# A change to a kernel

A Trainium2 kernel in Tile. Each change is traced through the code before it is run; then its result is given, and at the end why.

## The inputs

From the reference program:

~~~python
D_MODEL = 1024
BATCH = 1
SEQ = 256
DEPTH = 1
HEAD_DIM = 64
N_HEADS_MOBA = 8
N_HEADS_SB = 8
MOBA_WIDTH = N_HEADS_MOBA * HEAD_DIM
SB_WIDTH = N_HEADS_SB * HEAD_DIM
N_BRANCHES = 2
IN_WIDTH = 3 * MOBA_WIDTH + 3 * SB_WIDTH + N_BRANCHES * D_MODEL
MOBA_BLOCK = 256
MOBA_TOPK = 3
MOBA_Q_CHUNK = 16
SB_Q_BLOCK = 128
D_FF = 2816
CONV_WIDTH = 3
REL_BUCKETS = 32
REL_MAX_DIST = 128
NORM_EPS = 1e-6
NEG_INF = -1e30
DEPTH_2 = 2
GRID_W = 64
CTX_LEN = 256
EPS = 1e-6
A_WIDTH = D_MODEL // 2
A_CONV_W = 31
B_GROUPS = 4
B_WIDTH = D_MODEL // 2
B_GROUP_DIM = B_WIDTH // B_GROUPS
C_WIDTH = D_MODEL // 2
C_CONV_W = 3
N_Q_HEADS = (D_MODEL // 2) // HEAD_DIM
N_KV_HEADS = max(N_Q_HEADS // 4, 1)
Q_GROUP = N_Q_HEADS // N_KV_HEADS
ATT_WIDTH = N_Q_HEADS * HEAD_DIM
KV_WIDTH = N_KV_HEADS * HEAD_DIM
WINDOW = 128
BLOCK = 128
ROPE_BASE = 10000.0
NEG_INF_2 = -1e30
EVEN_IN = 3 * A_WIDTH + 2 * B_WIDTH
EVEN_MIX = A_WIDTH + B_WIDTH
ODD_MIX = C_WIDTH + ATT_WIDTH
def setup_inputs(seed=0):
    out = dict(first_inputs(seed))
    for name, value in second_inputs(seed + 1).items():
        if name != "x":
            out[name + "_2"] = value
    return out
def setup_inputs(seed=0):
    import zlib
    import numpy as np
    out = dict(_drawn_inputs(seed))
    spreads = {}
    factors = {'b_conv': 4.628,
     'ctx_2': 16.248,
     'c_ctx_2': 7.575,
     'e_norm_2': 8.0,
     'e_b_mod_2': 5.238,
     'e_a_conv_b_2': 8.0,
     'e_a_ln_g_2': 8.0,
     'e_a_ln_b_2': 8.0,
     'e_a_pw_b_2': 8.0,
     'o_norm_2': 7.673,
     'o_b_mod_2': 3.637,
     'o_sink_2': 8.0,
     'final_norm_2': 8.43}
    for name, (base, spread) in spreads.items():
        noise = np.random.default_rng([zlib.crc32(name.encode()), seed]).standard_normal(out[name].shape)
        drawn = base * np.exp(spread * noise) if base else spread * noise
        out[name] = __import__('jax').numpy.asarray(drawn.astype(out[name].dtype))
    for name, factor in factors.items():
        out[name] = (out[name] * factor).astype(out[name].dtype)
    return out
~~~

## The kernel

This version passes the check below. Parts that the changes do not touch are left out, as marked.

~~~python
import math
from contextlib import ExitStack
import numpy as np
import concourse.bass as bass
import concourse.tile as tile
from concourse import mybir
from concourse._compat import with_exitstack
F = mybir.dt.float32
R = mybir.dt.float32r
AF = mybir.ActivationFunctionType
ALU = mybir.AluOpType
PSUM = bass.MemoryType.PSUM
# ... lines 13 to 15 left out
DFF = 2816
NEG = -1e30
EPS = 1e-6
# ... lines 19 to 23 left out
def shape_constants():
    f = np.float32
    p = np.arange(128)
    eye = np.eye(128, dtype=f)
# ... lines 28 to 63 left out
class Parts:
    def __init__(self, hi, lo, per):
        self.hi, self.lo, self.per = hi, lo, per
    def h(self, k):
        return self.hi[k // self.per][:, k % self.per]
    def l(self, k):
        return self.lo[k // self.per][:, k % self.per]
    def hs(self, k, n):
        return self.hi[k // self.per][:, k % self.per : k % self.per + n]
    def ls(self, k, n):
        return self.lo[k // self.per][:, k % self.per : k % self.per + n]
@with_exitstack
def whole(ctx: ExitStack, tc: tile.TileContext, I, out):
    nc = tc.nc
    V, S, PE, G, Q = nc.vector, nc.scalar, nc.tensor, nc.gpsimd, nc.sync
    cp = ctx.enter_context(tc.tile_pool(name="cp", bufs=1))
    wp = ctx.enter_context(tc.tile_pool(name="wp", bufs=4))
    bp = ctx.enter_context(tc.tile_pool(name="bp", bufs=BIG))
    tp = ctx.enter_context(tc.tile_pool(name="tp", bufs=6))
    up = ctx.enter_context(tc.tile_pool(name="up", bufs=2))
    sp = ctx.enter_context(tc.tile_pool(name="sp", bufs=8))
    mm = ctx.enter_context(tc.tile_pool(name="mm", bufs=3, space=PSUM))
    at = ctx.enter_context(tc.tile_pool(name="at", bufs=4, space=PSUM))
    sm = ctx.enter_context(tc.tile_pool(name="sm", bufs=1, space=PSUM))
    dp = ctx.enter_context(tc.tile_pool(name="dp", bufs=1, space=DRAM))
    uid = [0]
    def nm(s):
        uid[0] += 1
        return f"{s}_{uid[0]}"
    def big(shape, dt=F, s="b"):
        return bp.tile(shape, dt, tag="b4", name=nm(s))
    def tmp(shape, dt=F, s="t"):
# ... lines 96 to 101 stand in the diff
        return mm.tile([128, 512], F, tag="mm", name=nm(s))
    def abank(s="pa"):
        return at.tile([128, 512], F, tag="at", name=nm(s))
    def two(ap):
# ... lines 106 to 110 left out
    def vrows(tl, specs, key, q=None):
        r = 0
        for name, ap in specs:
            n = ap.shape[0]
            (q or G).dma_start(tl[r : r + n, :], ap)
# ... lines 116 to 118 left out
    def vtrans(key, tl, n):
        ps = abank()
        PE.transpose(ps[:, :n], tl[:n, :], eye[:n, :n])
        o = cp.tile([128, n], F, tag=f"vT{key}", name=f"vT{key}")
        V.tensor_copy(o, ps[:, :n])
        vT[key] = o
    def col(name, i, n=1):
        k, r = pos[name]
        return vT[k][:, r + i : r + i + n]
    k0 = cp.tile([128, 260], F, tag="k0", name="k0")
    eye, sel, ones = k0[:, 0:128], k0[:, 128:132], k0[:, 132:260]
    c_rows = tmp([8, 128], s="cr")
    Q.dma_start(c_rows, r128(I["c"][0]))
    Q.dma_start(k0, I["k_0"])
    def tokens(src, s):
        t = [big([128, D], s=s) for _ in range(2)]
# ... lines 135 to 137 left out
    x_in = tokens(I["x"], "xin")
    def load(src, nk, ncol):
        raw = wp.tile([128, 2048], F, tag="raw", name=nm("raw"))
# ... lines 141 to 143 left out
    def split(v, k, c):
        h = wp.tile([128, k, c], R, tag="wh", name=nm("wh"))
        l = wp.tile([128, k, c], R, tag="wl", name=nm("wl"))
        S.copy(h, v)
        V.tensor_tensor(l, v, h.bitcast(F), op=ALU.subtract)
        return h, l
    def split_to(src, hv, lv):
        S.copy(hv, src)
        V.tensor_tensor(lv, src, hv.bitcast(F), op=ALU.subtract)
    def parts(k, s):
        nt = -(-k // 4)
        return Parts([big([128, 4, 256], R, s + "h") for _ in range(nt)],
                     [big([128, 4, 256], R, s + "l") for _ in range(nt)], 4)
    cz1 = cp.tile([128, 8, 32], F, tag="cz1", name="cz1")
    cz2 = cp.tile([128, 8, 32], F, tag="cz2", name="cz2")
    G.memset(cz1, 0.0)
    G.memset(cz2, 0.0)
    nhalf = cp.tile([128, 4], F, tag="nhalf", name="nhalf")
    G.memset(nhalf, -0.5)
    def silu_cols(cols_ap, n, dsts):
        th = small(n, "th")
        S.activation(th, cols_ap, AF.Tanh, scale=0.5)
        V.scalar_tensor_tensor(th, th, 1.0, cols_ap, op0=ALU.add, op1=ALU.mult)
        for i, d in enumerate(dsts):
            V.tensor_scalar(d, th[:, 8 * i : 8 * i + 8], 0.5, None, op0=ALU.mult)
    ps = abank()
# ... lines 170 to 175 stand in the diff
            PE.matmul(ps[:, 2 * j : 2 * j + 2], ms[:, 128 * j : 128 * j + 128], sel[:, 0:2],
                      start=j == 0, stop=True, skip_group_check=True)
        return ps[:, 0 : 2 * n].rearrange("p (j s) -> p j s", s=2)
    def mod_done(dst, cps, kind, bname, g, i0, n):
        bc = col(bname, i0, n)
        if kind == "sc":
            V.scalar_tensor_tensor(dst, cps, 1.0, bc, op0=ALU.add, op1=ALU.add)
            V.tensor_tensor(dst, dst, col(g, i0 % 8, n), op=ALU.mult)
        else:
            V.tensor_tensor(dst, cps, bc, op=ALU.add)
            if kind == "half":
                V.tensor_scalar(dst, dst, 0.5, None, op0=ALU.mult)
    def mod_vec(w, cz, off, b, kind, g, outs):
        ts = [cp.tile([128, 8], F, tag=nm("mc"), name=nm("mc")) for _ in outs]
        for half in range(2):
            o0 = off + 512 * half
            ps = sm.tile([128, 512], F, tag="sm", name=nm("psm"))
            for c in range(2):
                raw = load(w[512 * c : 512 * c + 512, o0 : o0 + 512], 4, 512)
                for q in range(4):
                    PE.matmul(ps[32 * q : 32 * q + 32, :], cz[:, 4 * c + q, :], raw[:, q, :],
                              start=c == 0, stop=c == 1, tile_position=(0, 32 * q))
                if c == 0:
# ... lines 199 to 210 stand in the diff
        yield from mod_vec(we, cz2, 0, "e_b", "sh", None, ["sh_e", "sh_ec"])
        yield from mod_vec(we, cz2, 1024, "e_b", "sc", "e_norm", ["sc_e", "sc_ec"])
        yield from mod_vec(wa, cz1, 2048, "b_ada", "half", None, ["gt_m"])
        yield from mod_vec(wa, cz1, 3072, "b_ada", "sh", None, ["sh_f"])
        yield from mod_vec(wa, cz1, 4096, "b_ada", "sc", "g_ffn", ["sc_f"])
        yield from mod_vec(wa, cz1, 5120, "b_ada", "gt", None, ["gt_f"])
        yield from mod_vec(wo, cz2, 0, "o_b", "sh", None, ["sh_o", "sh_oc"])
        yield from mod_vec(wo, cz2, 1024, "o_b", "sc", "o_norm", ["sc_o", "sc_oc"])
        yield from mod_vec(we, cz2, 2048, "e_b", "half", None, ["gt_e", "gt_ec"])
        yield from mod_vec(wo, cz2, 2048, "o_b", "half", None, ["gt_o"])
    fl = fillers()
    done = [0]
    def fill(n, limit=99):
# ... lines 224 to 234 stand in the diff
            for j in range(2):
                for a in range(2):
                    k = 2 * k2 + j
                    PE.transpose(ps[:, 256 * j + 128 * a : 256 * j + 128 * a + 128],
                                 xin[a][:, 128 * k : 128 * k + 128], eye)
            if k2 % 2:
                S.copy(xT[:, 2 * k2 : 2 * k2 + 2, :], two(ps))
            else:
                V.tensor_copy(xT[:, 2 * k2 : 2 * k2 + 2, :], two(ps))
    def rstd_tokens(xin):
        ss = small(2, "ss")
        for a in range(2):
            junk = big([128, D], s="junk")
            S.activation(junk, xin[a], AF.Square, accum_out=ss[:, a : a + 1])
        V.tensor_scalar(ss, ss, 1.0 / D, EPS, op0=ALU.mult, op1=ALU.add)
        r = small(2, "rstd")
        G.tensor_tensor(r, ss, nhalf[:, 0:2], op=ALU.pow)
        return r
    class Sums:
        def __init__(self, n, m=1):
# ... lines 255 to 260 stand in the diff
            PE.matmul(self.ps[32 * g : 32 * g + 32, 256 * w : 256 * w + 256], ones[:, 0:32], sl,
                      start=w == 0 and i < 4, stop=i >= self.n - 4, tile_position=(0, 32 * g),
# ... lines 263 to 268 stand in the diff
            ps = abank()
            for t in range(2 * self.m):
                PE.matmul(ps[:, t : t + 1], part[:, 128 * t : 128 * t + 128], sel[:, s : s + 1],
                          start=t == 0, stop=True, skip_group_check=True)
            return ps[:, 0 : 2 * self.m]
# ... lines 274 to 280 stand in the diff
        r = small(n, "rstd")
        G.tensor_tensor(r, ve, nhalf[:, 0:n], op=ALU.pow)
        return r
    def spread(r):
        ps = abank()
        for t in range(2):
            dg = tmp([128, 128], s="dg")
            V.tensor_scalar(dg, eye, r[:, t : t + 1], None, op0=ALU.mult)
            PE.matmul(ps[:, 128 * t : 128 * t + 128], ones, dg, start=t == 0, stop=True, skip_group_check=True)
        return ps[:, 0:256]
    def modulated(xT, rb, A, B, X, ks=range(8)):
        for k in ks:
            u = tmp([128, 256], s="um")
            V.scalar_tensor_tensor(u, xT[:, k], A[:, k : k + 1], rb, op0=ALU.mult, op1=ALU.mult)
            S.activation(X.h(k), u, AF.Identity, bias=B[:, k : k + 1])
            V.scalar_tensor_tensor(X.l(k), u, B[:, k : k + 1], X.h(k).bitcast(F), op0=ALU.add, op1=ALU.subtract)
    def mac_b(dst, h, l, c, X, k, kk, first, last):
        wh, wl = h[:, kk, c : c + 128], l[:, kk, c : c + 128]
        PE.matmul(dst, wh, X.h(k), start=first, stop=False, skip_group_check=True)
        PE.matmul(dst, wh, X.l(k), start=False, stop=False, skip_group_check=True)
        PE.matmul(dst, wl, X.h(k), start=False, stop=last, skip_group_check=True)
    def proj_b(src, nk, Xs, evac, hook=None):
        ncol = src.shape[1]
        wid = min(512 if nk == 4 else 256, ncol)
        kc = min(nk, 8)
        ns = len(Xs)
        for c in range(0, ncol, wid):
            raws = [(k0_, min(kc, nk - k0_)) for k0_ in range(0, nk, kc)]
            pss = None
            for k0_, kn in raws:
                rv = load(src[128 * k0_ : 128 * (k0_ + kn), c : c + wid], kn, wid)
                per = min(1024 // kc, wid)
                if pss is None:
                    pss = [bank() for _ in range(wid // 128 * ns // 2)]
                for s0 in range(0, wid, per):
                    h, l = split(rv[:, :, s0 : s0 + per], kn, per)
                    for j in range(per // 128):
                        ct = s0 // 128 + j
                        for kk in range(kn):
                            k = k0_ + kk
                            for i, X in enumerate(Xs):
                                u = ct * ns + i
                                dst = pss[u // 2][:, 256 * (u % 2) : 256 * (u % 2) + 256]
                                mac_b(dst, h, l, 128 * j, X, k, kk, k == 0 and u % 2 == 0, k == nk - 1)
                        if k0_ + kn == nk and (ns == 2 or ct % 2 == 1):
                            evac(c // 128 + ct, pss[(ct * ns + ns - 1) // 2])
                if hook:
                    hook()
    def proj_a(src, Xs, evac, hook=None):
        pss = [bank() for _ in range(2 * len(Xs))]
        for c in range(2):
            raw = load(src[512 * c : 512 * c + 512, :], 4, 512)
            for s in range(2):
                h, l = split(raw[:, 2 * s : 2 * s + 2, :], 2, 512)
                for kk in range(2):
                    mac_a(pss, Xs, h[:, kk], l[:, kk], 4 * c + 2 * s + kk)
            if hook:
                hook()
        for i, p in enumerate(pss):
            evac(i, p)
    def mac_a(pss, Xs, wh, wl, k):
        for i, p in enumerate(pss):
            X, t0 = Xs[i // 2], 128 * (i % 2)
# ... lines 344 to 347 left out
    xT = cp.tile([128, 8, 256], F, tag="xT", name="xT")
    X = parts(8, "xm")
    A_m = cp.tile([128, 8], F, tag="A_m", name="A_m")
    B_m = cp.tile([128, 8], F, tag="B_m", name="B_m")
    win = I["w_in"][0]
    v0, v1 = tmp([128, 128], s="v0"), tmp([128, 128], s="v1")
    pieces = ((0, 1), (1, 1), (2, 2), (4, 2), (6, 2))
    def ada_load(k0_, n):
        res = []
        for i in range(2):
            c0 = 1024 * i + 128 * k0_
# ... lines 359 to 365 left out
    def ada_use(k0_, n, raws):
        ps = sm.tile([128, 512], F, tag="sm", name=nm("psm"))
# ... lines 368 to 374 left out
        ms = tmp([128, 2 * w], s="msb")
        S.copy(ms, ps[:, : 2 * w])
        cps = mod_cols(ms, 2 * n)
# ... lines 378 to 436 left out
    ps = abank()
# ... lines 438 to 440 left out
    ps = abank()
# ... lines 442 to 456 left out
    cT = cp.tile([128, 8, 256], F, tag="cT", name="cT")
    c_in = tokens(I["ctx_2"], "cin")
    transposed(c_in, cT)
    rbc = cp.tile([128, 256], F, tag="rbc", name="rbc")
    sums = Sums(8)
# ... lines 462 to 464 left out
    def qk_proj(c0, scale, s, n):
        o = big([128, 4, 256], s=s)
        def ev(ct, ps):
            V.tensor_scalar(o[:, ct - 1 : ct + 1, :], two(ps), scale, None, op0=ALU.mult)
# ... lines 469 to 471 left out
        ps = abank()
# ... lines 473 to 481 left out
    XA = parts(4, "oa")
    def moba_1(hp):
# ... lines 484 to 497 left out
        for i, (o, a, b) in enumerate(views):
            V.tensor_tensor_reduce(out=o, in0=a, in1=b, op0=ALU.add, op1=ALU.max, accum_out=m[:, i : i + 1],
                                   scale=1.0, scalar=-3e38)
# ... lines 501 to 528 left out
    XB = parts(4, "ob")
# ... lines 530 to 540 left out
        S.activation(l, l, AF.Exp, scale=-1.0)
        S.activation(l, l, AF.Ln, bias=1.0)
        V.scalar_tensor_tensor(l, zs, 0.0, l, op0=ALU.max, op1=ALU.add)
# ... lines 544 to 560 left out
    put(1, [("b_conv", r128(I["b_conv"][0])), ("o_b", r128(I["o_b_mod_2"][0])),
            ("a_b", r128(I["e_a_conv_b_2"][0])), ("ln_g", r128(I["e_a_ln_g_2"][0])),
            ("ln_b", r128(I["e_a_ln_b_2"][0])), ("pw_b", r128(I["e_a_pw_b_2"][0])),
            ("c_w", I["o_c_conv_w_2"][0].rearrange("t (n p) -> (t n) p", p=128)),
            ("fin", r128(I["final_norm_2"]))])
    put(2, [("w_c0", r128(I["w_conv"][0, 0])), ("w_c1", r128(I["w_conv"][0, 1]))])
    put(3, [("w_c2", r128(I["w_conv"][0, 2]))])
    put(4, [("a_w", I["e_a_conv_w_2"][0].rearrange("t (n p) -> (t n) p", p=128))])
    V.tensor_scalar(vT[4], vT[4], 0.5, None, op0=ALU.mult)
    V.tensor_scalar(col("ln_g", 0, 8), col("ln_g", 0, 8), 0.5, None, op0=ALU.mult)
    need("sc_ec")
    XC = parts(8, "xc")
    modulated(cT, rbc, cols["sc_ec"], cols["sh_ec"], XC)
    ewin = I["e_w_in_2"][0]
    def conv_in(X, U):
        G.memset(U[:, :, 0:15], 0.0)
        G.memset(U[:, :, 271:286], 0.0)
        for i in range(2):
            val = tmp([128, 2, 256], s="av")
            proj_b(ewin[:, 256 * i : 256 * i + 256], 8, [X], lambda ct, ps: S.copy(val, two(ps)))
            def ev_glu(ct, ps):
                t = tmp([128, 2, 256], s="ag")
                S.activation(t, two(ps), AF.Tanh, scale=0.5)
                V.scalar_tensor_tensor(U[:, 2 * i : 2 * i + 2, 15:271], t, 1.0, val, op0=ALU.add, op1=ALU.mult)
            proj_b(ewin[:, 512 + 256 * i : 768 + 256 * i], 8, [X], ev_glu)
    def conv_taps(U, cv):
        for c in range(4):
            acc = cv[:, c]
            V.tensor_scalar(acc, U[:, c, 0:256], col("a_w", c), col("a_b", c), op0=ALU.mult, op1=ALU.add)
            yield
            for t in range(1, 31):
                V.scalar_tensor_tensor(acc, U[:, c, t : t + 256], col("a_w", 4 * t + c), acc,
                                       op0=ALU.mult, op1=ALU.add)
                yield
    def run(gen, n=999):
        for _ in range(n):
            if next(gen, 1) == 1:
                return
    def layer_norm(cv, LU):
# ... lines 600 to 612 stand in the diff
        rb = spread(rstd_of(sums.result(3)))
# ... lines 614 to 620 stand in the diff
            split_to(u, LU.h(c), LU.l(c))
    Uc = up.tile([128, 4, 286], F, tag="u", name="Uc")
    conv_in(XC, Uc)
    cvc = big([128, 4, 256], s="cvc")
    ctaps = conv_taps(Uc, cvc)
    XM = parts(8, "mix")
    def mixed(cg):
        c0 = 256 * cg
        def tanh_to(t):
            return lambda ct, ps: S.activation(t, two(ps), AF.Tanh, scale=0.5)
        def ev_a(ct, ps):
            V.scalar_tensor_tensor(m, ta, 1.0, two(ps), op0=ALU.add, op1=ALU.mult)
        def ev_b(ct, ps):
            V.scalar_tensor_tensor(tb, tb, 1.0, two(ps), op0=ALU.add, op1=ALU.mult)
# ... lines 635 to 651 stand in the diff
                                       op0=ALU.mult, op1=ALU.add)
# ... lines 653 to 663 stand in the diff
        for j in range(2):
            c = c0 + j
            p = ps[:, 256 * j : 256 * j + 256]
            S.activation(dst[:, j], p, AF.Identity, scale=col("w_c2", c), bias=col("b_conv", c))
            V.scalar_tensor_tensor(dst[:, j, 1:], p[:, :-1], col("w_c1", c), dst[:, j, 1:],
                                   op0=ALU.mult, op1=ALU.add)
            V.scalar_tensor_tensor(dst[:, j, 2:], p[:, :-2], col("w_c0", c), dst[:, j, 2:],
                                   op0=ALU.mult, op1=ALU.add)
    def up_pair(i):
        val = tmp([128, 2, 256], s="val")
        def ev_gt(ct, ps):
            gt = tmp([128, 2, 256], s="gate")
            conv3(22 + 2 * i, ps, gt)
            S.activation(gt, gt, AF.Gelu_apprx_tanh)
# ... lines 678 to 732 stand in the diff
        kct = tmp([128, 512], s="kc")
        Q.dma_start(kct, I["k_c"][:, 512 * k : 512 * k + 512])
        split_to(kct, fh[:, k], fo[:, k])
    kd = tmp([128, 256], s="kd")
    Q.dma_start(kd, I["k_d"])
    fw = tmp([128, 4, 128], s="fw")
    Q.dma_start(fw, I["e_b_fw_2"][0].rearrange("g d e -> d g e"))
    abh = tmp3([128, 2, 512], "abh", R)
    abl = tmp3([128, 2, 512], "abl", R)
    for i in range(2):
# ... lines 743 to 755 stand in the diff
            for k in range(2):
                PE.matmul(ps, vsh[:, k], fh[:, k], start=k == 0, stop=False)
                PE.matmul(ps, vsl[:, k], fh[:, k], start=False, stop=False)
                PE.matmul(ps, vsh[:, k], fo[:, k], start=False, stop=k == 1)
            ph = tmp([128, 512], R, "ph")
            pl = tmp([128, 512], R, "pl")
            split_to(ps, ph, pl)
# ... lines 763 to 766 left out
                PE.matmul(d, ah, xh, start=s == 0 and i == 0, stop=False, skip_group_check=True)
                PE.matmul(d, ah, xl, start=False, stop=False, skip_group_check=True)
                PE.matmul(d, al, xh, start=False, stop=i == 1, skip_group_check=True)
        t = tmp([128, 512], s="yb")
# ... lines 771 to 793 stand in the diff
    msk = big([128, 896], s="msk")
    Q.dma_start(msk, I["k_f"])
    sink = small(8, "sink")
    so = I["o_sink_2"]
    Q.dma_start(sink, bass.AP(tensor=so.tensor, offset=so.offset, ap=[[0, 128], [1, 8]]))
    def roped(raw, dst, n):
        ps = abank()
        w = n * 256
        PE.matmul(ps[:, :w], swap, raw, start=True, stop=True)
        cs = rope[:, None, 0:256].to_broadcast([128, n, 256])
        sn = rope[:, None, 256:512].to_broadcast([128, n, 256])
        t = tmp([128, n, 256], s="rt")
        V.tensor_tensor(t, ps[:, :w].rearrange("p (a b) -> p a b", a=n), sn, op=ALU.mult)
        V.tensor_tensor(dst, raw.rearrange("p (a b) -> p a b", a=n), cs, op=ALU.mult)
        V.tensor_tensor(dst, dst, t, op=ALU.add)
    def proj_perm(c0, evac):
        ps = None
        raws = [load(win[512 * half : 512 * half + 512, c0 : c0 + 512], 4, 512) for half in range(2)]
        for t in range(4):
            h = wp.tile([128, 8, 128], R, tag="wh", name=nm("wh"))
            l = wp.tile([128, 8, 128], R, tag="wl", name=nm("wl"))
            for half in range(2):
                v = raws[half].rearrange("p k (g t d) -> p k g t d", g=2, t=4)[:, :, :, t, :]
                hv = h[:, 4 * half : 4 * half + 4, :].rearrange("p k (g d) -> p k g d", g=2)
                lv = l[:, 4 * half : 4 * half + 4, :].rearrange("p k (g d) -> p k g d", g=2)
                split_to(v, hv, lv)
            if t % 2 == 0:
                ps = bank()
            for k in range(8):
# ... lines 823 to 848 stand in the diff
        h = t + 4 * j
# ... lines 850 to 856 stand in the diff
                               scale=1.0, scalar=-3e38)
        V.tensor_scalar(m, m, sink[:, h : h + 1], -1.0, op0=ALU.max, op1=ALU.mult)
        den, es = small(1, "wd"), small(1, "we")
        S.activation(s, s, AF.Exp, bias=m, accum_out=den)
        S.activation(es, sink[:, h : h + 1], AF.Exp, bias=m)
        V.tensor_tensor(den, den, es, op=ALU.add)
        V.reciprocal(den, den)
        V.tensor_scalar(s, s, den, None, op0=ALU.mult)
        return s
    pTs = {}
    def win_2(u, s):
# ... lines 868 to 870 left out
        tps = abank()
        for k in range(4):
            PE.transpose(tps[:, 128 * k : 128 * k + 128], s[:, 128 * k : 128 * k + 128], eye)
        S.copy(pTs[j][:, :, 128 * qt : 128 * qt + 128], tps.rearrange("p (a b) -> p a b", a=4))
        if u % 4 < 3:
            return
        ps = abank()
        for k in range(4):
            for i in range(2):
                PE.matmul(ps[64 * i : 64 * i + 64, 0:256], vv[:, k, 64 * i : 64 * i + 64], pTs[i][:, k],
# ... lines 881 to 883 left out
    ccs = big([128, 4, 256], s="cc")
    proj_b(win[:, 512:1024], 8, [XO], lambda ct, ps: S.copy(ccs[:, ct - 1 : ct + 1, :], two(ps)))
    cw = big([128, 4, 256], s="cw")
    def ev_cx(ct, ps):
        pc = up.tile([128, 2, 258], F, tag="u", name=nm("pc"))
        G.memset(pc[:, :, 0:1], 0.0)
        G.memset(pc[:, :, 257:258], 0.0)
        V.tensor_tensor(pc[:, :, 1:257], two(ps), ccs[:, ct - 1 : ct + 1, :], op=ALU.mult)
        for c in (ct - 1, ct):
            o, pv = cw[:, c], pc[:, c % 2]
            V.tensor_scalar(o, pv[:, 0:256], col("c_w", c), None, op0=ALU.mult)
            for t in (1, 2):
                V.scalar_tensor_tensor(o, pv[:, t : t + 256], col("c_w", 4 * t + c), o, op0=ALU.mult, op1=ALU.add)
    proj_b(win[:, 1024:1536], 8, [XO], ev_cx)
    def ev_cb(ct, ps):
        o = cw[:, ct - 1 : ct + 1, :]
        V.tensor_tensor(o, o, two(ps), op=ALU.mult)
    proj_b(win[:, 0:512], 8, [XO], ev_cb)
    Z = parts(8, "z")
    def ev_cg(ct, ps):
        t = tmp([128, 2, 256], s="cg")
        S.activation(t, two(ps), AF.Tanh, scale=0.5)
        V.scalar_tensor_tensor(t, t, 1.0, two(ps), op0=ALU.add, op1=ALU.mult)
        V.tensor_tensor(t, t, cw[:, ct - 1 : ct + 1, :], op=ALU.mult)
        split_to(t, Z.hs(ct - 1, 2), Z.ls(ct - 1, 2))
    proj_b(win[:, 1536:2048], 8, [XO], ev_cg)
    def ev_ag(t, ps):
        s = tmp([128, 2, 256], s="sag")
        S.activation(s, two(ps), AF.Tanh, scale=0.5)
        V.scalar_tensor_tensor(s, s, 1.0, two(ps), op0=ALU.add, op1=ALU.mult)
        V.tensor_tensor(s, s, att[:, t - 1 : t + 1, :], op=ALU.mult)
        split_to(s, Z.hs(3 + t, 2), Z.ls(3 + t, 2))
    proj_perm(2816, ev_ag)
    wout = I["o_w_out_2"][0]
    sums = Sums(8)
    gate = cols["gt_o"]
    ys = [[None, None], [None, None]]
    for c in range(0, D, 256):
        raw = wp.tile([128, 8, 256], F, tag="raw", name=nm("raw"))
        Q.dma_start(raw[:, 0:4, :], wout[0:512, c : c + 256].rearrange("(k p) c -> p k c", p=128))
        for g in range(2):
            Q.dma_start(raw[64 * g : 64 * g + 64, 4:8, :],
                        wout[512 + 256 * g : 768 + 256 * g, c : c + 256].rearrange("(t d) c -> d t c", d=64))
        if c % 512 == 0:
            tps = [abank() for _ in range(2)]
        ps = bank()
        for j in range(2):
            h, l = split(raw[:, :, 128 * j : 128 * j + 128], 8, 128)
            d = ps[:, 256 * j : 256 * j + 256]
            for k in range(8):
                mac_b(d, h, l, 0, Z, k, k, j == 0 and k == 0, k == 7)
            ct = c // 128 + j
            V.scalar_tensor_tensor(xT[:, ct], d, gate[:, ct : ct + 1], xT[:, ct], op0=ALU.mult, op1=ALU.add)
            plain_squares(ct, xT, sums)
            V.tensor_scalar(xT[:, ct], xT[:, ct], col("fin", ct), None, op0=ALU.mult)
            for a in range(2):
                PE.transpose(tps[a][:, 128 * (ct % 4) : 128 * (ct % 4) + 128],
                             xT[:, ct, 128 * a : 128 * a + 128], eye)
        if c == 256:
            for a in range(2):
                ys[0][a] = tmp([128, 512], s="y0")
                S.copy(ys[0][a], tps[a])
    ys[1] = tps
    r = rstd_of(sums.result(2))
    for f in (1, 0):
        for a in range(2):
            o = tmp([128, 512], s="o")
            if a == 0:
                S.activation(o, ys[f][a], AF.Copy, scale=r[:, a : a + 1])
            else:
                V.tensor_scalar(o, ys[f][a], r[:, a : a + 1], None, op0=ALU.mult)
            Q.dma_start(out[0, 128 * a : 128 * a + 128, 512 * f : 512 * f + 512], o)
_INS = [
    "x", "c", "w_ada", "b_ada", "g_mix", "w_in", "w_br_moba", "w_br_sb", "w_out", "rel_bias", "g_ffn", "w_up",
    "w_conv", "b_conv", "w_down", "g_final", "c_2", "ctx_2", "c_ctx_2", "e_norm_2", "e_w_mod_2", "e_b_mod_2",
    "e_w_in_2", "e_a_conv_w_2", "e_a_conv_b_2", "e_a_ln_g_2", "e_a_ln_b_2", "e_a_pw_w_2", "e_a_pw_b_2", "e_b_fw_2",
    "e_w_out_2", "o_norm_2", "o_w_mod_2", "o_b_mod_2", "o_w_in_2", "o_c_conv_w_2", "o_sink_2", "o_w_out_2",
    "final_norm_2",
]
def kernel(**inputs):
# ... lines 964 to 971 left out
    for n, a in given.items():
        arrays[f"in_{n}"] = a
        aps[n] = nc.dram_tensor(f"in_{n}", a.shape, _mybir.dt.from_np(a.dtype), kind="ExternalInput").ap()
    out = nc.dram_tensor("out_0_dram", (1, T, D), _mybir.dt.float32, kind="ExternalOutput").ap()
# ... lines 976 to 979 left out
~~~

## The check

Each version is built for the chip and then run in the instruction-level simulator with its race detector on. The run must end, and the outputs must be finite and agree with the reference within bounds. A version can fail by a data race, a semaphore race, a deadlock, NaN or inf, wrong values, a read of memory that it has not written, or a refusal by the build. The simulator fills memory that was never written with NaN and refuses most reads of bytes that still belong to an earlier tile. Tile gives a tile its slot at its first write; tiles of one tag take their slots in the order in which the code first writes them, while other ready work may be reordered; a deadlock over slots is found when the kernel is built.

## Change 1, to the kernel above

~~~diff
--- before.py
+++ after.py
@@ -96,6 +96,8 @@
         return tp.tile(shape, dt, tag="t2", name=nm(s))
     def tmp3(shape, s="t3", dt=F):
         return tp.tile(shape, dt, tag="t3", name=nm(s), bufs=4)
+    def tmpw(shape, s):
+        return tp.tile(shape, F, tag="ws", name=nm(s), bufs=3)
     def small(n, s="s"):
         return sp.tile([128, n], F, tag=f"s{n}", name=nm(s))
     def bank(s="ps"):
@@ -170,6 +172,10 @@
     PE.transpose(ps[:, :8], c_rows, eye[:8, :8])
     silu_cols(ps[:, :8], 8, [cz1[:, :, 0]])
     cols = {}
+    pending = []
+    def flush():
+        while pending:
+            pending.pop(0)()
     def mod_cols(ms, n):
         ps = sm.tile([128, 512], F, tag="sm", name=nm("pmc"))
         for j in range(n):
@@ -199,12 +205,14 @@
                     yield
             ms = tmp([128, 512], s="msb")
             S.copy(ms, ps)
-            cps = mod_cols(ms, 4)
-            for i in range(len(outs)):
-                mod_done(ts[i][:, 4 * half : 4 * half + 4], cps[:, :, i], kind, b, g, o0 // 128, 4)
-            if half == 1:
-                for i, o in enumerate(outs):
-                    cols[o] = ts[i]
+            def finish(half=half, ms=ms, o0=o0):
+                cps = mod_cols(ms, 4)
+                for i in range(len(outs)):
+                    mod_done(ts[i][:, 4 * half : 4 * half + 4], cps[:, :, i], kind, b, g, o0 // 128, 4)
+                if half == 1:
+                    for i, o in enumerate(outs):
+                        cols[o] = ts[i]
+            pending.append(finish)
             yield
     wa, we, wo = I["w_ada"][0], I["e_w_mod_2"][0], I["o_w_mod_2"][0]
     def fillers():
@@ -224,11 +232,14 @@
         for _ in range(n):
             if done[0] < limit:
                 done[0] += 1
+                flush()
                 next(fl, None)
     def need(name):
+        flush()
         while name not in cols:
             done[0] += 1
             next(fl)
+            flush()
     def transposed(xin, xT):
         for k2 in range(4):
             ps = abank()
@@ -255,6 +266,13 @@
             self.ps = abank()
             self.n, self.m = n, m
             self.i = [0] * m
+            self.late = []
+        def later(self, sl, w=0):
+            self.late.append((sl, w))
+        def catch_up(self):
+            for sl, w in self.late:
+                self.add(sl, w)
+            self.late = []
         def add(self, sl, w=0):
             i = self.i[w]
             g = i % 4
@@ -263,6 +281,7 @@
                       skip_group_check=True)
             self.i[w] += 1
         def result(self, s):
+            self.catch_up()
             w = 256 * self.m
             part = tmp([128, 512], s="part")
             S.copy(part[:, :w], self.ps[:, :w])
@@ -274,7 +293,7 @@
     def plain_squares(c, xT, sums):
         sq = tmp([128, 256], s="sq")
         S.activation(sq, xT[:, c], AF.Square)
-        sums.add(sq)
+        sums.later(sq)
     def rstd_of(mean_sq, n=2):
         ve = small(n, "ve")
         V.tensor_scalar(ve, mean_sq, EPS, None, op0=ALU.add)
@@ -600,13 +619,13 @@
         ps = abank()
         for c in range(4):
             PE.matmul(ps[:, 0:256], ones, cv[:, c], start=c == 0, stop=c == 3)
-        mean = tmp([128, 256], s="mean")
+        mean = tmpw([128, 256], "mean")
         S.activation(mean, ps[:, 0:256], AF.Copy, scale=1.0 / 512)
         sums = Sums(4)
         for h in range(2):
             cc = cv[:, 2 * h : 2 * h + 2, :]
             V.tensor_tensor(cc, cc, mean[:, None, :].to_broadcast([128, 2, 256]), op=ALU.subtract)
-            sq = tmp([128, 2, 256], s="sq")
+            sq = tmpw([128, 2, 256], "sq")
             S.activation(sq, cc, AF.Square)
             for j in range(2):
                 sums.add(sq[:, j])
@@ -614,7 +633,7 @@
         for c in range(4):
             u = cv[:, c]
             V.tensor_tensor(u, u, rb, op=ALU.mult)
-            t = tmp([128, 256], s="lt")
+            t = tmpw([128, 256], "lt")
             S.activation(t, u, AF.Tanh, scale=col("ln_g", c), bias=col("ln_b", c))
             V.tensor_scalar(u, u, col("ln_g", c), col("ln_b", c), op0=ALU.mult, op1=ALU.add)
             V.scalar_tensor_tensor(u, t, 1.0, u, op0=ALU.add, op1=ALU.mult)
@@ -635,17 +654,18 @@
             V.tensor_tensor(tb, tb, m, op=ALU.add)
             split_to(tb, XM.hs(2 * cg, 2), XM.ls(2 * cg, 2))
         ta = tmp([128, 2, 256], s="ta")
-        proj_b(win[:, 3072 + c0 : 3328 + c0], 8, [X], tanh_to(ta), hook=lambda: (run(ctaps, 9), fill(1)))
+        proj_b(win[:, 3072 + c0 : 3328 + c0], 8, [X], tanh_to(ta), hook=lambda: (run(ctaps, 5), fill(1)))
         m = tmp([128, 2, 256], s="ma")
-        proj_b(I["w_br_moba"][0][:, c0 : c0 + 256], 4, [XA], ev_a, hook=lambda: run(ctaps, 5))
+        proj_b(I["w_br_moba"][0][:, c0 : c0 + 256], 4, [XA], ev_a, hook=lambda: run(ctaps, 3))
         tb = tmp([128, 2, 256], s="tb")
-        proj_b(win[:, 4096 + c0 : 4352 + c0], 8, [X], tanh_to(tb), hook=lambda: (run(ctaps, 9), fill(1)))
-        proj_b(I["w_br_sb"][0][:, c0 : c0 + 256], 4, [XB], ev_b, hook=lambda: run(ctaps, 5))
+        proj_b(win[:, 4096 + c0 : 4352 + c0], 8, [X], tanh_to(tb), hook=lambda: (run(ctaps, 5), fill(1)))
+        proj_b(I["w_br_sb"][0][:, c0 : c0 + 256], 4, [XB], ev_b, hook=lambda: run(ctaps, 3))
     for cg in range(4):
         mixed(cg)
     need("gt_m")
     def residual(xT, gate, sums, squares):
         def ev(ct, ps):
+            sums.catch_up()
             for j in range(2):
                 c = ct - 1 + j
                 V.scalar_tensor_tensor(xT[:, c], ps[:, 256 * j : 256 * j + 256], gate[:, c : c + 1], xT[:, c],
@@ -653,11 +673,11 @@
                 squares(c, xT, sums)
         return ev
     sums = Sums(8)
-    proj_b(I["w_out"][0], 8, [XM], residual(xT, cols["gt_m"], sums, plain_squares), hook=lambda: (run(ctaps, 8), fill(1)))
+    proj_b(I["w_out"][0], 8, [XM], residual(xT, cols["gt_m"], sums, plain_squares), hook=lambda: (run(ctaps, 4), fill(1)))
     need("sc_f")
-    need("gt_f")
     X = parts(8, "xf")
     modulated(xT, spread(rstd_of(sums.result(2))), cols["sc_f"], cols["sh_f"], X)
+    need("gt_f")
     XH = parts(22, "hf")
     wup = I["w_up"][0]
     def conv3(c0, ps, dst):
@@ -678,55 +698,13 @@
             V.tensor_tensor(gt, gt, val, op=ALU.mult)
             split_to(gt, XH.hs(2 * i, 2), XH.ls(2 * i, 2))
         proj_b(wup[:, 256 * i : 256 * i + 256], 8, [X], lambda ct, ps: conv3(2 * i, ps, val),
-               hook=lambda: run(ctaps, 4))
-        proj_b(wup[:, DFF + 256 * i : DFF + 256 * i + 256], 8, [X], ev_gt, hook=lambda: (run(ctaps, 4), fill(1, 32)))
+               hook=lambda: run(ctaps, 3))
+        proj_b(wup[:, DFF + 256 * i : DFF + 256 * i + 256], 8, [X], ev_gt, hook=lambda: (run(ctaps, 3), fill(1, 32)))
     for i in range(11):
         up_pair(i)
     run(ctaps)
     LC = parts(4, "lc")
     layer_norm(cvc, LC)
-    XC = parts(8, "xc")
-    modulated(cT, rbc, cols["sc_ec"], cols["sh_ec"], XC)
-    sums = Sums(8, 2)
-    def both_squares(c, xT, sums):
-        sq = tmp([128, 2, 256], s="sq")
-        S.activation(sq[:, 0], xT[:, c], AF.Square)
-        S.activation(sq[:, 1], xT[:, c], AF.Square, scale=col("g_final", c))
-        for w in range(2):
-            sums.add(sq[:, w], w)
-    proj_b(I["w_down"][0], 22, [XH], residual(xT, cols["gt_f"], sums, both_squares))
-    need("gt_e")
-    res = sums.result(2)
-    ve = small(4, "ve")
-    V.tensor_scalar(ve[:, 0:2], res[:, 0:2], EPS, None, op0=ALU.add)
-    V.scalar_tensor_tensor(ve[:, 2:4], ve[:, 0:2], EPS, res[:, 2:4], op0=ALU.mult, op1=ALU.add)
-    r12 = small(4, "r12")
-    G.tensor_tensor(r12, ve, nhalf, op=ALU.pow)
-    Ag = cp.tile([128, 8], F, tag="Ag", name="Ag")
-    V.tensor_tensor(Ag, cols["sc_e"], col("g_final", 0, 8), op=ALU.mult)
-    X = parts(8, "xe")
-    rb2 = spread(r12[:, 2:4])
-    modulated(xT, rb2, Ag, cols["sh_e"], X)
-    rb1 = spread(r12[:, 0:2])
-    for k in range(8):
-        V.scalar_tensor_tensor(xT[:, k], xT[:, k], col("g_final", k), rb1, op0=ALU.mult, op1=ALU.mult)
-    Ux = up.tile([128, 4, 286], F, tag="u", name="Ux")
-    conv_in(X, Ux)
-    cvx = big([128, 4, 256], s="cvx")
-    xtaps = conv_taps(Ux, cvx)
-    def silu_gate(c0):
-        sg = [big([128, 2, 512], s="sg") for _ in range(2)]
-        def ev(ct, ps):
-            o = sg[ct // 2][:, ct % 2]
-            S.activation(o, ps, AF.Tanh, scale=0.5)
-            V.scalar_tensor_tensor(o, o, 1.0, ps, op0=ALU.add, op1=ALU.mult)
-        proj_b(ewin[:, c0 : c0 + 512], 8, [X, XC], ev, hook=lambda: run(xtaps, 20))
-        return sg
-    sga = silu_gate(1024)
-    bv = [big([128, 2, 512], s="bv") for _ in range(2)]
-    proj_a(ewin[:, 1536:2048], [X, XC], lambda i, ps: S.copy(bv[i // 2][:, i % 2], ps), hook=lambda: run(xtaps, 20))
-    sgb = silu_gate(2048)
-    run(xtaps)
     fh = tmp3([128, 2, 512], "fh", R)
     fo = tmp3([128, 2, 512], "fo", R)
     for k in range(2):
@@ -743,13 +721,52 @@
         ps = abank()
         PE.matmul(ps, kd[:, 128 * i : 128 * i + 128], fw.rearrange("p g e -> p (g e)"), start=True, stop=True)
         split_to(ps, abh[:, i], abl[:, i])
-    LX = parts(4, "lx")
-    layer_norm(cvx, LX)
-    Y, YC = parts(8, "y"), parts(8, "yc")
-    for g in range(4):
+    XC = parts(8, "xc")
+    modulated(cT, rbc, cols["sc_ec"], cols["sh_ec"], XC)
+    sums = Sums(8, 2)
+    def both_squares(c, xT, sums):
+        sq = tmp([128, 2, 256], s="sq")
+        S.activation(sq[:, 0], xT[:, c], AF.Square)
+        S.activation(sq[:, 1], xT[:, c], AF.Square, scale=col("g_final", c))
+        for w in range(2):
+            sums.later(sq[:, w], w)
+    proj_b(I["w_down"][0], 22, [XH], residual(xT, cols["gt_f"], sums, both_squares))
+    res = sums.result(2)
+    ve = small(4, "ve")
+    V.tensor_scalar(ve[:, 0:2], res[:, 0:2], EPS, None, op0=ALU.add)
+    V.scalar_tensor_tensor(ve[:, 2:4], ve[:, 0:2], EPS, res[:, 2:4], op0=ALU.mult, op1=ALU.add)
+    r12 = small(4, "r12")
+    G.tensor_tensor(r12, ve, nhalf, op=ALU.pow)
+    Ag = cp.tile([128, 8], F, tag="Ag", name="Ag")
+    V.tensor_tensor(Ag, cols["sc_e"], col("g_final", 0, 8), op=ALU.mult)
+    X = parts(8, "xe")
+    rb2 = spread(r12[:, 2:4])
+    modulated(xT, rb2, Ag, cols["sh_e"], X)
+    need("gt_e")
+    rb1 = spread(r12[:, 0:2])
+    for k in range(8):
+        V.scalar_tensor_tensor(xT[:, k], xT[:, k], col("g_final", k), rb1, op0=ALU.mult, op1=ALU.mult)
+    Ux = up.tile([128, 4, 286], F, tag="u", name="Ux")
+    conv_in(X, Ux)
+    cvx = big([128, 4, 256], s="cvx")
+    xtaps = conv_taps(Ux, cvx)
+    def silu_gate(c0):
+        sg = [big([128, 2, 512], s="sg") for _ in range(2)]
+        def ev(ct, ps):
+            o = sg[ct // 2][:, ct % 2]
+            S.activation(o, ps, AF.Tanh, scale=0.5)
+            V.scalar_tensor_tensor(o, o, 1.0, ps, op0=ALU.add, op1=ALU.mult)
+        proj_b(ewin[:, c0 : c0 + 512], 8, [X, XC], ev, hook=lambda: run(xtaps, 14))
+        return sg
+    sga = silu_gate(1024)
+    sgb = silu_gate(2048)
+    bv = [big([128, 2, 512], s="bv") for _ in range(2)]
+    proj_a(ewin[:, 1536:2048], [X, XC], lambda i, ps: S.copy(bv[i // 2][:, i % 2], ps), hook=lambda: run(xtaps, 14))
+    YC, Y = parts(8, "yc"), parts(8, "y")
+    def fourier(g):
         yps = abank()
         for s in range(2):
-            ps = abank()
+            ps = bank()
             vsh = tmp([128, 2, 128], R, "vsh")
             vsl = tmp([128, 2, 128], R, "vsl")
             split_to(bv[s][:, :, 128 * g : 128 * g + 128], vsh, vsl)
@@ -771,23 +788,31 @@
         V.tensor_tensor(t, yps, sgb[g // 2][:, g % 2], op=ALU.mult)
         for s, P in enumerate((Y, YC)):
             split_to(t[:, 256 * s : 256 * s + 256], P.h(4 + g), P.l(4 + g))
-    def ev_pw(ct, ps):
-        t = tmp([128, 512], s="ya")
-        V.scalar_tensor_tensor(t, ps, col("pw_b", ct), sga[ct // 2][:, ct % 2], op0=ALU.add, op1=ALU.mult)
-        for s, P in enumerate((Y, YC)):
-            split_to(t[:, 256 * s : 256 * s + 256], P.h(ct), P.l(ct))
-    proj_b(I["e_a_pw_w_2"][0], 4, [LX, LC], ev_pw)
-    sums_x, sums_c = Sums(8), Sums(8)
-    def ev_eout(ct, ps):
-        for s, (t, gate, sums) in enumerate(((xT, cols["gt_e"], sums_x), (cT, cols["gt_ec"], sums_c))):
-            V.scalar_tensor_tensor(t[:, ct], ps[:, 256 * s : 256 * s + 256], gate[:, ct : ct + 1], t[:, ct],
-                                   op0=ALU.mult, op1=ALU.add)
-            plain_squares(ct, t, sums)
-    proj_b(I["e_w_out_2"][0], 8, [Y, YC], ev_eout)
-    need("gt_o")
-    XO, XK = parts(8, "xo"), parts(8, "xk")
+    for g in range(4):
+        fourier(g)
+        run(xtaps, 12)
+    run(xtaps)
+    def pointwise(L, P, s):
+        def ev(ct, ps):
+            t = tmp([128, 2, 256], s="ya")
+            for j in range(2):
+                c = ct - 1 + j
+                V.scalar_tensor_tensor(t[:, j], ps[:, 256 * j : 256 * j + 256], col("pw_b", c),
+                                       sga[c // 2][:, c % 2, 256 * s : 256 * s + 256], op0=ALU.add, op1=ALU.mult)
+            split_to(t, P.hs(ct - 1, 2), P.ls(ct - 1, 2))
+        proj_b(I["e_a_pw_w_2"][0], 4, [L], ev)
+    LX = parts(4, "lx")
+    layer_norm(cvx, LX)
+    pointwise(LC, YC, 1)
+    sums_c = Sums(8)
+    proj_b(I["e_w_out_2"][0], 8, [YC], residual(cT, cols["gt_ec"], sums_c, plain_squares))
+    pointwise(LX, Y, 0)
+    XK = parts(8, "xk")
+    modulated(cT, spread(rstd_of(sums_c.result(2))), cols["sc_oc"], cols["sh_oc"], XK)
+    sums_x = Sums(8)
+    proj_b(I["e_w_out_2"][0], 8, [Y], residual(xT, cols["gt_e"], sums_x, plain_squares))
+    XO = parts(8, "xo")
     modulated(xT, spread(rstd_of(sums_x.result(2))), cols["sc_o"], cols["sh_o"], XO)
-    modulated(cT, spread(rstd_of(sums_c.result(2))), cols["sc_oc"], cols["sh_oc"], XK)
     win = I["o_w_in_2"][0]
     rope = big([128, 512], s="rope")
     Q.dma_start(rope, I["k_e"])
@@ -823,26 +848,33 @@
                 mac_b(ps[:, 256 * (t % 2) : 256 * (t % 2) + 256], h, l, 0, XO, k, k, t % 2 == 0 and k == 0, k == 7)
             if t % 2 == 1:
                 evac(t, ps)
+    def keys_values(Xk, s):
+        res = []
+        proj_b(win[:, 2560:2816], 8, [Xk], lambda ct, ps: res.append(ps))
+        c = slice(256 * s, 256 * s + 256)
+        if s:
+            S.copy(kT[:, c], res[0][:, 0:256])
+        else:
+            kr = tmp([128, 256], s="kr")
+            S.copy(kr, res[0][:, 0:256])
+            roped(kr, kT[:, None, c], 1)
+        S.copy(vt[:, c], res[0][:, 256:512])
+        ps = abank()
+        for t in range(2):
+            PE.transpose(ps[:, 128 * t : 128 * t + 128], vt[:, 256 * s + 128 * t : 256 * s + 128 * t + 128], eye)
+        S.copy(vv[:, 2 * s : 2 * s + 2, :], ps[:, 0:256].rearrange("p (a b) -> p a b", a=2))
+    kTv = big([128, 1024], s="kT")
+    kT, vt = kTv[:, 0:512], kTv[:, 512:1024]
+    vv = big([128, 4, 128], s="vv")
+    keys_values(XK, 1)
+    need("gt_o")
     qT = big([128, 4, 256], s="qT")
     def ev_q(t, ps):
         raw = tmp([128, 512], s="qr")
         S.activation(raw, ps, AF.Copy, scale=0.125)
         roped(raw, qT[:, t - 1 : t + 1, :], 2)
     proj_perm(2048, ev_q)
-    kv = []
-    proj_b(win[:, 2560:2816], 8, [XO, XK], lambda ct, ps: kv.append(ps))
-    kTv = big([128, 1024], s="kT")
-    kT, vt = kTv[:, 0:512], kTv[:, 512:1024]
-    kr = tmp([128, 256], s="kr")
-    S.copy(kr, kv[0][:, 0:256])
-    S.copy(kT[:, 256:512], kv[0][:, 256:512])
-    roped(kr, kT[:, None, 0:256], 1)
-    S.copy(vt, kv[1])
-    ps = abank()
-    for t in range(4):
-        PE.transpose(ps[:, 128 * t : 128 * t + 128], vt[:, 128 * t : 128 * t + 128], eye)
-    vv = big([128, 4, 128], s="vv")
-    S.copy(vv.rearrange("p a b -> p (a b)"), ps)
+    keys_values(XO, 0)
     att = big([128, 4, 256], s="att")
     def win_1(u):
         t, j, qt = u // 4, u // 2 % 2, u % 2
@@ -850,7 +882,7 @@
         ps = abank()
         PE.matmul(ps, qT[64 * j : 64 * j + 64, t, 128 * qt : 128 * qt + 128], kT[64 * j : 64 * j + 64, :],
                   start=True, stop=True)
-        s = tp.tile([128, 512], F, tag="ws", name=nm("ws"), bufs=3)
+        s = tmpw([128, 512], "ws")
         m = small(1, "wm")
         mk = msk[:, 384:896] if qt == 0 else msk[:, 0:512]
         V.tensor_tensor_reduce(out=s, in0=ps, in1=mk, op0=ALU.add, op1=ALU.max, accum_out=m,
~~~

### Trace

1. Hunks in order.
- `tmpw`: pool `tp`, tag "ws", bufs=3, fp32.
- `pending`/`flush`: a host-side list of deferred closures.
- `mod_vec`: the `mod_cols`/`mod_done` part moves into `finish`; touches `ms` (t2, 6 slots), bank "sm" (1 slot), `cols`.
- `fill`/`need`: call `flush()`.
- `Sums.later`/`catch_up`; `result` catches up; `plain_squares` defers its matmul; touches `sq` (t2), banks "at" (4 slots).
- `layer_norm`: `mean`, `sq`, `lt` move from t2 to ws.
- `mixed`, w_out, `up_pair`: smaller `ctaps` counts; `residual` catches up; `need("gt_f")` moves down.
- The Fourier constants (t3: `fh`, `fo`, `abh`, `abl`) move before w_down; `need("gt_e")` moves down; `bv` (b4) comes after `sgb`.
- `fourier(g)`: inner `ps` moves from "at" to "mm" (3 slots).
- `pointwise` and e_w_out run once per stream.
- `keys_values` replaces the joint k/v projection; `need("gt_o")` moves down.
- `win_1` uses `tmpw`.

2. Does deferring `finish` break the one "sm" slot? Each half: `ps` written, yield at `c == 0`, second group, `S.copy(ms, ps)`, append, yield. `finish` is pending only after the last read of `ps`. Both `fill` and `need` flush before `next(fl)`, so `pmc` is written and read before the next `psm`. At the `c == 0` yield nothing is pending. The loop values are bound by `half=half, ms=ms, o0=o0`; `ts` is per call. Closed.

3. Does `ms` outlive six t2 slots? It is now released by PE matmuls issued at the next `fill`. In `mixed`, hooks run after `evac`. Sequence: `ta`, ms1, `m`, `tb`, flush(ms1), ms2, next `ta`, flush(ms2). At most `ta`, `m`, `tb` and two `ms` are live: 5 of 6. In `up_pair`: `val`, `gt`, ms, next `val`, `gt`, flush: three to five live. At w_out: `ms` plus up to four `sq`. After the last `fill(1, 32)` a pending `ms` is held until `need("gt_e")`. The `fill` calls of lines 378 to 560 are left out, so whether one is pending there cannot be counted. If one is, five slots remain. The constants use `kct`, `kct`, `kd`, `fw`, each read before w_down. w_down holds one `sq` per `c`: two written per evac, the previous two released by `sums.catch_up()`. That is `ms` + 4, within 6.

4. Are the `cols` names present when read? `sh_e`, `sc_e` precede `gt_m` in `fillers`. `sh_o`, `sc_o`, `sh_oc`, `sc_oc` precede `gt_e`, and `need("gt_e")` flushes until the name exists, so they are finished before `modulated(cT, …, XK)`. `gt_f` is needed before w_down, `gt_o` before `gate = cols["gt_o"]`. The moved `need("gt_e")` stands between the readers of `rb2` and `spread` for `rb1`, and of the shared tags uses only "sm", raw and t2.

5. Deferred squares in `residual`. w_out, ns=1, wid=256: evac at ct=1, 3, 5, 7. At ct=1 nothing is late; `sq0`, `sq1` are queued. At ct=3 they are added. At ct=7 `sq4`, `sq5` are added and `sq6`, `sq7` are left to `result`. `add` order stays 0..7, so `start=w == 0 and i < 4` still opens each quadrant once. For `Sums(8, 2)` the order is (c0,w0), (c0,w1), (c1,w0) as before. The Trainium skill, "PSUM — Partial Sum Buffer", states that a start clears the bits over bank × quadrant and that a later matmul overwrites where the bit is clear; w=1, i<4 follows the w=0 start in its quadrant and so overwrites. Values are unchanged.

6. Other callers of `plain_squares`. The lines after `sums = Sums(8)` for `rbc` (462 to 464) are left out and are not judged. The final loop is printed in full: `for c in range(0, D, 256)`, `for j in range(2)`, `plain_squares(ct, xT, sums)`. It does not go through `residual` and has no `catch_up`. Every `sq` is now read only in `sums.result(2)`, after the loop.

7. The t2 tiles of that loop, in first-write order:
- c=0: sq0, sq1.
- c=256: sq2, sq3, then `ys[0][0]`, `ys[0][1]` (`tmp([128, 512], s="y0")`).
- c=512: sq4, sq5.
- c=768: sq6, sq7.
- `result`: `part = tmp([128, 512], s="part")`.
With `bufs=6`, sq0 to sq3 and the two `y0` fill the tag. sq4 is the seventh and needs a release.

8. Can reordering free a slot? The catch-up matmuls for sq0 to sq3 depend only on those tiles and on `self.ps`. If they are hoisted ahead, four slots come free in turn and the chain needs examination. Both `y0` tiles are read only in the last loop, scaled by `r`, which needs all eight adds, so they hold two slots to the end. The add of sq0 writes quadrant 0 of `self.ps`, an "at" tile that gets its slot at this first write. The "at" writes in code order are now: `tps[0]`, `tps[1]` (c=0), `tps[0]`, `tps[1]` (c=512), then `sums.ps`, then the bank in `result`. Before the change `sums.ps` came first, at ct=0. Tiles of one tag are first written in code order, so `sums.ps` cannot be written before the second `tps` pair is.

9. Following the chain. The second `tps` pair is first written at ct=4 by `PE.transpose(tps[a]…, xT[:, ct, …])`. That reads `xT[:, 4]` after `V.tensor_scalar(xT[:, ct], xT[:, ct], col("fin", ct), …)`. This overwrite must follow the read in `S.activation(sq, xT[:, c], AF.Square)` for sq4. sq4 needs a t2 slot. The six holders are sq0 to sq3, released only by adds into `sums.ps`, and two `y0`, released after `r`. The cycle is: sq4 slot → add of sq0 → first write of `sums.ps` → first write of second `tps` → `fin` scaling of `xT[:, 4]` → sq4. No schedule breaks it. This is a deadlock over slots, found at build.

10. Remaining places, briefly.
- `layer_norm`: `mean`, sq(h=0), sq(h=1) are 3 of 3 ws slots; each `lt` follows their release, since `rb` needs the sums. The ws size stays 2 KiB (`[128, 2, 256]` fp32).
- t3: four tiles in four slots, held to `fourier`; other t3 users lie in lines left out.
- `keys_values`: 256 columns, one bank, evac at ct=1; columns 0:256 hold k, 256:512 hold v. s=1 fills `kT[:, 256:512]` unroped and `vv[:, 2:4]`, s=0 the other halves, both before `win_1`. Layout matches the old one.
- `pointwise`: nk=4, wid=512, two banks, evac at ct=1, 3; `sga[c // 2][:, c % 2, 256 * s…]` gives X at s=0, XC at s=1.
- Taps: `run(ctaps)` and `run(xtaps)` drain the 124 steps before each `layer_norm`.
- b4: `YC`, `Y`, `sga`, `sgb`, `bv`, `LC`, `cvx` overlap longer; `BIG` is left out, so no total can be formed.

11. Weighing. No space growth or illegal operand shows in the printed lines, and the value paths traced stay the same. The slot cycle of steps 7 to 9 rests on printed lines and holds on every schedule, and it is met at build, before any simulation. The b4 count is an open second source of the same failure. The forecast is a deadlock.

Verdict before the run: it deadlocks (chance of passing: 5 in 100).

### Result

The version deadlocked.

~~~text
DeadlockException: Deadlock detected!
Tile sq_1402_9296 (needed by I-9297, InstActivation from kernel.py::295) is waiting for a slot of tag 't2' of pool 'tp' (bufs=6); all of that tag's slots are held by sq_1382_9144, sq_1385_9178, sq_1390_9217, sq_1393_9251, y0_1394_9256, y0_1395_9258.
If the tiles on a line above must be live at the same time, raise bufs= for their tag or give some of them another tag.
  line 1008, in kernel: with _tile.TileContext(nc) as tc:
~~~

## Trying a fix

Steps 7 to 9 found this: `sq_1402_9296` is their sq4, and the six t2 holders are sq0 to sq3 (`sq_1382_9144` to `sq_1393_9251`) and both `y0`. The loop that bypasses `residual` needs its own `catch_up`, before each new square.

~~~diff
--- before.py
+++ after.py
@@ -965,4 +965,5 @@
             for k in range(8):
                 mac_b(d, h, l, 0, Z, k, k, j == 0 and k == 0, k == 7)
+            sums.catch_up()
             ct = c // 128 + j
             V.scalar_tensor_tensor(xT[:, ct], d, gate[:, ct : ct + 1], xT[:, ct], op0=ALU.mult, op1=ALU.add)
~~~

At ct=1 the add of sq0 first writes `sums.ps`, ahead of the second `tps` pair, which breaks the cycle. At most two `sq` and two `y0` then need t2 slots. In "at", `sums.ps`, the second pair and the bank in `result` need at most four slots, the first pair being released by the `y0` copies. Adds keep their order 0 to 7. The remaining risk is a wrong value or race elsewhere in the large change that the build error hid. Chance of passing: 88 in 100.

The patched version passed the check.

The pass confirms that draining the queue inside the final loop removes the slot deadlock, and that no wrong value or race lay behind it for the check; the patched version was not run on a chip. The patch cures the fault. It gives up only the deferral to the end in this loop: each add now stands one square late. One `catch_up` per `c`, before the `j` loop, would likely serve too; that was not run.

## Why change 1 failed

The rule is Tile's order of first writes within a tag: `sums.ps` cannot take its bank before the tiles that the code first writes ahead of it. A read moved late can thus wait on a tile that itself waits for that read's release. Before the change, `sums.add(sq)` protected the loop: it opened `sums.ps` first, at ct=0, and released each square at once.

The build stops; the fault is a deadlock over slots found at build, not a wrong value.

On a chip. The build stops while the instructions are being ordered, so no program exists and nothing reaches a chip.

The trace in hindsight. Steps 6 to 9 decided it and hold: the missing `catch_up`, the count of t2, and the chain through "at". The message prints the holders but not the chain; the pass with `sums.ps` opened at ct=1 agrees with it. Step 3 is wrong in one detail that changes nothing: `mod_vec` also yields at `c == 0`, so `ms` is written at every second `fill`, and the sequence in `mixed` with ms1 and ms2 at consecutive `fill` calls cannot occur; its bound of five is only loose. Steps 3, 6 and 10 left doubts over left-out lines: the `fill` calls, the `rbc` sums, other t3 users and `BIG`. The patched version differs only in the final loop, so its pass closes those doubts, the b4 count included, for the build and the simulator.

To carry over. When a shared helper defers the only read of a pooled tile, list every caller and find where each one drains the queue; where none does before the end, count the tiles of that tag held meanwhile, long-lived ones included, against `bufs`, and check whether the deferred read's own output tile is now first written later in its tag.
